# A change to a kernel

A Trainium2 kernel in Tile. Each change is traced through the code before it is run; then its result is given, and at the end why.

## The inputs

From the reference program:

~~~python
D_MODEL = 1024
BATCH = 1
SEQ = 256
DEPTH = 2
HEAD_DIM = 64
NSA_HEADS = 8
NSA_KV_HEADS = 2
NSA_GROUP = NSA_HEADS // NSA_KV_HEADS
MOBA_HEADS = 8
MIX_WIDTH = (NSA_HEADS + MOBA_HEADS) * HEAD_DIM
ROT_DIM = HEAD_DIM // 4
ROPE_THETA = 500000.0
CMP_LEN = 32
CMP_STRIDE = 16
CMP_HIDDEN = 256
SLC_BLOCK = 64
SLC_TOPN = 16
WINDOW = 512
MOBA_BLOCK = 256
MOBA_TOPK = 3
Q_BLOCK = 128
SLC_CHUNK = 128
MOBA_CHUNK = 32
D_FF = 2816
EPS = 1e-6
NEG = -1e30
FORCE_BONUS = 1e4
NSA_Q_COLS = NSA_HEADS * HEAD_DIM
NSA_KV_COLS = 3 * 2 * NSA_KV_HEADS * HEAD_DIM
NSA_GATE_COLS = NSA_HEADS * 3
MOBA_COLS = 3 * MOBA_HEADS * HEAD_DIM
IN_COLS = NSA_Q_COLS + NSA_KV_COLS + NSA_GATE_COLS + MOBA_COLS
kernel_name = "hymba_nsa_moba_macaron"
_drawn_inputs = setup_inputs
def setup_inputs(seed: int = 0) -> dict:
    key = jax.random.key(seed)
    ks = jax.random.split(key, 19)
    def w(k, shape, fan_in):
        return jax.random.normal(k, shape, jnp.float32) * fan_in ** -0.5
    def gain(k, shape):
        return 1.0 + 0.02 * jax.random.normal(k, shape, jnp.float32)
    return {
        "x": jax.random.normal(ks[0], (BATCH, SEQ, D_MODEL), jnp.float32),
        "norm_ffn1": gain(ks[1], (DEPTH, D_MODEL)),
        "w_ffn1_gate": w(ks[2], (DEPTH, D_MODEL, D_FF), D_MODEL),
        "w_ffn1_up": w(ks[3], (DEPTH, D_MODEL, D_FF), D_MODEL),
        "w_ffn1_down": w(ks[4], (DEPTH, D_FF, D_MODEL), D_FF),
        "norm_mix": gain(ks[5], (DEPTH, D_MODEL)),
        "w_in": w(ks[6], (DEPTH, D_MODEL, IN_COLS), D_MODEL),
        "pos_ck": 0.1 * jax.random.normal(ks[7], (DEPTH, CMP_LEN, HEAD_DIM), jnp.float32),
        "w_ck1": w(ks[8], (DEPTH, CMP_LEN * HEAD_DIM, CMP_HIDDEN), CMP_LEN * HEAD_DIM),
        "w_ck2": w(ks[9], (DEPTH, CMP_HIDDEN, HEAD_DIM), CMP_HIDDEN),
        "pos_cv": 0.1 * jax.random.normal(ks[10], (DEPTH, CMP_LEN, HEAD_DIM), jnp.float32),
        "w_cv1": w(ks[11], (DEPTH, CMP_LEN * HEAD_DIM, CMP_HIDDEN), CMP_LEN * HEAD_DIM),
        "w_cv2": w(ks[12], (DEPTH, CMP_HIDDEN, HEAD_DIM), CMP_HIDDEN),
        "w_out": w(ks[13], (DEPTH, MIX_WIDTH, D_MODEL), MIX_WIDTH),
        "norm_ffn2": gain(ks[14], (DEPTH, D_MODEL)),
        "w_ffn2_gate": w(ks[15], (DEPTH, D_MODEL, D_FF), D_MODEL),
        "w_ffn2_up": w(ks[16], (DEPTH, D_MODEL, D_FF), D_MODEL),
        "w_ffn2_down": w(ks[17], (DEPTH, D_FF, D_MODEL), D_FF),
        "norm_final": gain(ks[18], (D_MODEL,)),
    }
def setup_inputs(seed=0):
    import zlib
    import numpy as np
    out = dict(_drawn_inputs(seed))
    spreads = {}
    factors = {'norm_ffn1': 4.442,
     'norm_mix': 5.672,
     'pos_ck': 8.0,
     'norm_ffn2': 5.092,
     'norm_final': 8.443,
     'pos_cv': 4.621}
    for name, (base, spread) in spreads.items():
        noise = np.random.default_rng([zlib.crc32(name.encode()), seed]).standard_normal(out[name].shape)
        drawn = base * np.exp(spread * noise) if base else spread * noise
        out[name] = __import__('jax').numpy.asarray(drawn.astype(out[name].dtype))
    for name, factor in factors.items():
        out[name] = (out[name] * factor).astype(out[name].dtype)
    return out
~~~

## The kernel

This version passes the check below. Parts that the changes do not touch are left out, as marked.

~~~python
from contextlib import ExitStack
import numpy as np
import concourse.bass as bass
from concourse import mybir
from concourse._compat import with_exitstack
F32 = mybir.dt.float32
BF16 = mybir.dt.bfloat16
F32R = mybir.dt.float32r
I32 = mybir.dt.int32
AF = mybir.ActivationFunctionType
OP = mybir.AluOpType
AX = mybir.AxisListType
D, S, L, DH = 1024, 256, 2, 64
FF = 2816
KT = D // 128
NJ = FF // 128
EPS = 1e-6
TAIL = 4
WARM = 24
LAG = 3
NEG = -1e30
FLOOR = -9e29
ROT = 16
THETA = 500000.0
NC_, CS, CL = 15, 16, 32
GCOL = 280
MOBA0 = 512 + 768 + 24
NORMS = [("norm_ffn1", 0), ("norm_mix", 0), ("norm_ffn2", 0),
         ("norm_ffn1", 1), ("norm_mix", 1), ("norm_ffn2", 1), ("norm_final", None)]
PHASES = [("ffn1", 0), ("mix", 0), ("ffn2", 0), ("ffn1", 1), ("mix", 1), ("ffn2", 1)]
# ... lines 31 to 48 left out
V_SPLIT = [(0, 3), (3, 6), (6, 8)]
def unit_cols(u):
    if u[0] == "v":
        a, b = V_SPLIT[u[3]]
        return (b - a) * GCOL
    return 1024
def all_units(phases):
    return [u for ph, l in phases for u in phase_units(ph, l)]
def pair_cols(base, a, b):
    return [(base + a * DH, base + (a + 1) * DH), (base + b * DH, base + (b + 1) * DH)]
ROWS = [None] * DH
for _d in range(ROT // 2):
    ROWS[8 * _d], ROWS[8 * _d + 4] = _d, _d + ROT // 2
_rest = iter(range(ROT, DH))
ROWS = [next(_rest) if r is None else r for r in ROWS]
def unit_data(u, w):
    kind, what, l, i = u
    if kind in ("gate", "up"):
        a = w[f"w_{what}_{kind}"][l][:, i * 128:(i + 1) * 128]
        return a.reshape(KT, 128, 128).transpose(1, 0, 2)
    if kind == "down":
        return w[f"w_{what}_down"][l][i * 128:(i + 1) * 128]
    if kind == "in":
        if what == "q":
            cols = pair_cols(0, i, 4 + i)
        elif what == "kv":
            cols = [(512 + i * 128, 512 + (i + 1) * 128)]
        else:
            base = MOBA0 + (512 if what == "mk" else 0)
            cols = [(base + i * 128, base + (i + 1) * 128)]
        a = np.concatenate([w["w_in"][l][:, s:e] for s, e in cols], axis=1)
        if what != "kv" or i in (2, 4):
            a = a.reshape(D, 2, DH)[:, :, ROWS].reshape(D, 128)
        return a.reshape(KT, 128, 128).transpose(1, 0, 2)
    if kind == "v":
        a0, b0 = V_SPLIT[i]
        m = w["w_in"][l]
        a = np.concatenate([m[:, 512 + 384:512 + 512], m[:, 512 + 640:512 + 768], m[:, 1280:1304]], axis=1)
        return a.reshape(KT, 128, GCOL)[a0:b0].transpose(1, 0, 2)
    if kind == "mv":
        a = w["w_in"][l][:, MOBA0 + 1024:MOBA0 + 1536]
        return a.reshape(KT, 128, 512)[2 * i:2 * i + 2].transpose(1, 0, 2)
    if kind == "out":
        m = w["w_out"][l]
# ... lines 93 to 96 left out
def constants():
    half = ROT // 2
    inv = np.power(np.float32(THETA), -(np.arange(0, ROT, 2, dtype=np.float32) / np.float32(ROT))).astype(np.float32)
    ang = np.arange(S, dtype=np.float32)[:, None] * inv[None, :]
    cos, sin = np.cos(ang).astype(np.float32), np.sin(ang).astype(np.float32)
    C = np.ones((128, S), np.float32)
    Sg = np.zeros((128, S), np.float32)
    for h in range(2):
        for d in range(half):
            C[h * 64 + 8 * d] = C[h * 64 + 8 * d + 4] = cos[:, d]
            Sg[h * 64 + 8 * d] = -sin[:, d]
# ... lines 108 to 131 left out
CONST = constants()
# ... lines 133 to 136 left out
CONST_COLS = _o
# ... lines 138 to 141 left out
SMALL_COLS = _o
def small_data(w):
    parts = []
    for l in range(L):
        pos = np.stack([w[n][l].reshape(16, 128) for n in ("pos_ck", "pos_cv")])
        parts.append(pos.transpose(2, 0, 1).reshape(128, 32))
        k2 = w["w_ck2"][l][:, ROWS].reshape(2, 128, 1, 64)
        parts.append(np.concatenate([k2, k2], axis=2).transpose(1, 0, 2, 3).reshape(128, 256))
        parts.append(w["w_cv2"][l].reshape(2, 128, 64).transpose(1, 0, 2).reshape(128, 128))
    parts.append(w["x"][0].reshape(2, 128, D).transpose(1, 0, 2).reshape(128, 2 * D))
    return np.ascontiguousarray(np.concatenate(parts, axis=1))
def gain_data(w):
    g = [w[n] if l is None else w[n][l] for n, l in NORMS]
    return np.ascontiguousarray(np.stack([a.reshape(KT, 128) for a in g]).transpose(2, 0, 1).reshape(128, 56))
def compress_data(w):
    a = np.stack([w["w_ck1"], w["w_cv1"]], axis=1).reshape(L, 2, 4, 4, 128, 256)
    return np.ascontiguousarray(a.transpose(0, 2, 4, 1, 3, 5))
class Stream:
    def __init__(self, nc, dram, units, raw_pool, hl_pool, n_raw, n_hl):
        self.nc, self.dram, self.units = nc, dram, units
        self.raw_pool, self.raw_free = raw_pool, n_raw
        self.hl_pool, self.hl_free = hl_pool, n_hl
        self.off, o = [], 0
        for u in units:
            self.off.append(o)
            o += 128 * unit_cols(u)
        self.raw, self.parts, self.waiting = {}, {}, None
        self.at_dma = self.at_split = self.at_use = 0
    def loads(self, n=99):
        while n and self.raw_free and self.at_dma < len(self.units):
            i = self.at_dma
            c = unit_cols(self.units[i])
            t = self.raw_pool.tile([128, 1024], F32, name="wraw")
            for a, b in self.pieces(i):
                src = bass.AP(tensor=self.dram.tensor, offset=self.dram.offset + self.off[i] + a,
                              ap=[[c, 128], [1, b - a]])
                self.last = self.nc.sync.dma_start(t[:, a:b], src).ins
            self.raw[i] = t
            self.raw_free -= 1
            self.at_dma += 1
            n -= 1
    def pieces(self, i):
        c = unit_cols(self.units[i])
        return [(0, c // 2), (c // 2, c)] if i < 2 else [(0, c)]
    def split(self, n=1, reserve=0, pool=False):
        while n and self.at_split < len(self.units) and self.hl_free > reserve:
            i = self.at_split
            self.loads()
            if i not in self.raw:
                self.low()
                self.loads()
            c = unit_cols(self.units[i])
            raw = self.raw.pop(i)
            hi = self.hl_pool.tile([128, 1024], F32R, name="whi")
            lo = self.hl_pool.tile([128, 1024], F32R, name="wlo")
            for a, b in self.pieces(i):
                self.nc.scalar.copy(hi[:, a:b], raw[:, a:b])
            self.low()
            self.waiting = (i, c, raw, hi, lo, self.nc.gpsimd if pool else self.nc.vector)
            self.hl_free -= 1
            self.at_split += 1
            n -= 1
    def low(self):
        if self.waiting:
            i, c, raw, hi, lo, eng = self.waiting
            self.waiting = None
            eng.tensor_sub(lo[:, :c], raw[:, :c], hi[:, :c].bitcast(F32))
            self.parts[i] = (hi, lo)
            self.raw_free += 1
            self.loads()
    def pump(self, n=9, reserve=1, pool=False):
        self.split(n, reserve, pool)
    def use(self, *expect):
        i = self.at_use
        u = self.units[i]
        assert u == expect or u[:1] + u[2:] == expect, (u, expect)
        self.at_use += 1
        while i not in self.parts:
            if self.waiting and self.waiting[0] == i:
                self.low()
                break
            before = self.at_split
            self.split(1)
            assert self.at_split > before, "no room to split a block that is due"
        return i, self.parts[i]
    def done(self, i):
        self.parts.pop(i)
        self.hl_free += 1
@with_exitstack
def trunk(ctx, tc, xin, wst, w1st, gains, glast, cst, small, out, phases=PHASES, n_raw=5, n_hl=7):
    nc = tc.nc
    V, A, G, T = nc.vector, nc.scalar, nc.gpsimd, nc.tensor
    base = ctx.enter_context(tc.tile_pool(name="base", bufs=1))
    rawp = ctx.enter_context(tc.tile_pool(name="raw", bufs=n_raw))
    hlp = ctx.enter_context(tc.tile_pool(name="hl", bufs=n_hl))
    mp = ctx.enter_context(tc.tile_pool(name="mix", bufs=1))
    ps = ctx.enter_context(tc.tile_pool(name="ps", bufs=1, space=bass.MemoryType.PSUM))
    st = Stream(nc, wst, all_units(phases), rawp, hlp, n_raw, n_hl)
    def load_aside(dst, src):
        with tc.issue_after(st.last):
            nc.sync.dma_start(dst, src)
    BUFS = {"A": 4, "B": 2, "C": 1, "D": 1}
    def bank(tag):
        return ps.tile([128, 512], F32, name="ps" + tag, tag="ps" + tag, bufs=BUFS[tag])
    X = base.tile([128, 2, D], F32, name="X")
    XF = mp.tile([128, KT, S], F32, name="XF", tag="KM", bufs=1)
    g_t = base.tile([128, 56], F32, name="g")
    ones = base.tile([128, 1], F32, name="ones")
    warm = base.tile([128, 1], F32, name="warm")
    sm_t = base.tile([128, SMALL_COLS], F32, name="small")
    cs_t = base.tile([128, CONST_COLS], F32, name="const")
    V.memset(ones, 1.0)
    zero = base.tile([128, 256], BF16, name="zero")
    V.memset(zero, 0.0)
    idle = bank("A")
    for _ in range(WARM):
        T.matmul(idle[:, :256], zero[:, :128], zero, start=True, stop=True)
    nc.scalar.dma_start(XF[:, :2], xin[:, :2])
    nc.scalar.dma_start(g_t, gains)
    A.activation(warm, ones, AF.Square)
    st.loads(1)
    for k in range(2, KT, 2):
        nc.sync.dma_start(XF[:, k:k + 2], xin[:, k:k + 2])
    st.loads()
    nc.scalar.dma_start(cs_t[:, :128], cst[:, :128])
    def con(n):
        a, c = CONST_AT[n]
        return cs_t[:, a:a + c]
    def sml(n):
        a, c = SMALL_AT[n]
        return sm_t[:, a:a + c]
    ident = con("ident")
    gcol = g_t.rearrange("p (n k) -> p n k", n=7)
    SW = base.tile([128, 4, S], F32, name="SW")
    KC = base.tile([128, 32], F32, name="KC")
    G.memset(SW, 0.0)
    G.memset(KC, 0.0)
    state = {}
    def x_split(d, ni, eng, src):
        xh, g = state["xh"][:, d], gcol[:, ni, d:d + 1]
        if eng is A:
            A.activation(xh, src, AF.Copy, scale=g)
        else:
            V.tensor_scalar(xh, src, g, None, op0=OP.mult)
        V.scalar_tensor_tensor(state["xl"][:, d], src, g, xh.bitcast(F32), op0=OP.mult, op1=OP.subtract)
    def x_new():
        state["xh"] = base.tile([128, KT, S], F32R, name="xh")
        state["xl"] = base.tile([128, KT, S], F32R, name="xl")
    def half_of(h):
        return slice(h * 512, (h + 1) * 512)
    def x_turn(i, h):
        if h == 0:
            x_new()
        for d0 in (4 * h, 4 * h + 2):
            b = bank("A")
            for d in (d0, d0 + 1):
                for t in range(2):
                    o = (d - d0) * S + t * 128
                    T.transpose(b[:, o:o + 128], X[:, t, d * 128:(d + 1) * 128], ident)
            for d in (d0, d0 + 1):
                x_split(d, i, A, b[:, (d - d0) * S:(d - d0 + 1) * S])
    def x_add(h, o):
        if h == 0:
            state["sq"] = base.tile([128, 2, 2], F32, name="sq", bufs=2)
        for t in range(2):
            V.tensor_add(X[:, t, half_of(h)], X[:, t, half_of(h)], o[t, h])
        for t in range(2):
            q = mp.tile([128, 512], F32, name="sqt", tag="P", bufs=3)
            A.activation(q, X[:, t, half_of(h)], AF.Square, accum_out=state["sq"][:, h, t:t + 1])
    def x_norm():
        sq = state["sq"]
        G.tensor_add(sq[:, 0], sq[:, 0], sq[:, 1])
        state["rs"] = inv_rms(sq[:, 0], G)
    def x_start():
        x_new()
        sq = state["sq"] = mp.tile([128, 2, S], F32, name="sqacc", tag="P", bufs=3)
        for d in range(KT):
            x_split(d, 0, V if d in (1, 3, 6) else A, XF[:, d])
        G.tensor_mul(sq, XF[:, :2], XF[:, :2])
        for d in range(2, KT, 2):
            q = mp.tile([128, 2, S], F32, name="sqt", tag="P", bufs=3)
            if d == 2:
                G.tensor_mul(q, XF[:, d:d + 2], XF[:, d:d + 2])
            else:
                A.activation(q, XF[:, d:d + 2], AF.Square)
            G.tensor_add(sq, sq, q)
    def last_add(t, h, o):
        if (t, h) == (0, 0):
            state["sq"] = base.tile([128, 2, 2], F32, name="sq", bufs=2)
            state["yg"] = mp.tile([128, 2, D], F32, name="yg", tag="mixn", bufs=1)
        x = X[:, t, half_of(h)]
        V.tensor_add(x, x, o[t, h])
        q = mp.tile([128, 512], F32, name="sqt", tag="P", bufs=3)
        A.activation(q, x, AF.Square, accum_out=state["sq"][:, t, h:h + 1])
        V.tensor_mul(state["yg"][:, t, half_of(h)], x, state["gain"][:, half_of(h)])
    def last_norm(t):
        sq, yg = state["sq"], state["yg"]
        V.tensor_add(sq[:, t, :1], sq[:, t, :1], sq[:, t, 1:])
        rs = inv_rms(sq[:, t, :1], V)
        for h in range(2):
            y = yg[:, t, half_of(h)]
            if h:
                V.tensor_scalar(y, y, rs, None, op0=OP.mult)
            else:
                A.activation(y, y, AF.Copy, scale=rs)
            (nc.scalar, nc.sync)[h].dma_start(out[t * 128:(t + 1) * 128, half_of(h)], y)
    INV = -3.0 / 16
    def inv_rms(ss, eng):
        n = ss.shape[-1]
        v = base.tile([128, 2, 2], F32, name="nv", bufs=2)[:, :, :n]
        y = base.tile([128, 2], F32, name="ny", bufs=2)[:, :n]
        t = base.tile([128, 2], F32, name="nt", bufs=2)[:, :n]
        u = base.tile([128, 2], F32, name="nu", bufs=2)[:, :n]
        def plus_times(o, a, c, b, scale):
            if eng is V:
                V.scalar_tensor_tensor(o, a, c, b, op0=OP.add, op1=OP.mult)
            else:
                G.tensor_scalar(u, a, c, scale, op0=OP.add, op1=OP.mult)
                G.tensor_mul(o, u, b)
        eng.tensor_scalar(v[:, 0], ss, 1.0 / D, EPS, op0=OP.mult, op1=OP.add)
        eng.tensor_scalar(y.bitcast(I32), v[:, 0].bitcast(I32), -0.5, float(0x5F3759DF), op0=OP.mult, op1=OP.add)
        eng.tensor_scalar(v[:, 1], v[:, 0], 9.0 / 64, None, op0=OP.mult)
        eng.tensor_mul(t, y, y)
        eng.tensor_mul(t, t, v[:, 0])
        plus_times(t, t, -10.0 / 3, t, 1.0)
        plus_times(y, t, 5.0, y, 1.0)
        eng.tensor_mul(t, y, y)
        eng.tensor_mul(t, t, v[:, 1])
        plus_times(y, t, -3.0, y, INV)
        return y
    def norm_start():
        b = bank("D")
        sq = state["sq"]
        G.tensor_add(sq[:, 0], sq[:, 0], sq[:, 1])
        for blk in range(2):
            T.matmul(b[:, blk:blk + 1], sq[:, 0, blk * 128:(blk + 1) * 128], ones, start=True, stop=True)
        ss = base.tile([128, 2], F32, name="ss")
        V.tensor_copy(ss, b[:, :2])
        state["rs"] = inv_rms(ss, G)
    def norm_bcast(half):
        b = bank("D")
        for blk in range(2):
            T.matmul(b[:, blk * 128:(blk + 1) * 128],
                     state["rs"][:, blk:blk + 1].to_broadcast([128, 128]), ident, start=True, stop=True)
        r = base.tile([128, S], F32, name="rbc")
        A.copy(r, b[:, :S])
        state["rbc"] = r
        if half:
            r5 = base.tile([128, S], F32, name="rbc5")
            A.activation(r5, b[:, :S], AF.Copy, scale=0.5)
            state["rbc5"] = r5
    def load_gain():
        state["gain"] = mp.tile([128, D], F32, name="gain", tag="KM", bufs=1)
        load_aside(state["gain"], bass.AP(tensor=glast.tensor, offset=glast.offset, ap=[[0, 128], [1, D]]))
        V.tensor_scalar(state["gain"], state["gain"], INV, None, op0=OP.mult)
    def three(o, hi, lo, xh, xl, first, last):
        T.matmul(o, hi, xh, start=first, stop=False, skip_group_check=True)
        T.matmul(o, hi, xl, start=False, stop=False, skip_group_check=True)
        T.matmul(o, lo, xh, start=False, stop=last, skip_group_check=True)
    def across(o, t, parts, hi, lo, first, last):
        c = slice(t * 128, (t + 1) * 128)
        T.matmul(o, parts[:, 0, c], hi, start=first, stop=False, skip_group_check=True)
        T.matmul(o, parts[:, 1, c], hi, start=False, stop=False, skip_group_check=True)
        T.matmul(o, parts[:, 0, c], lo, start=False, stop=last, skip_group_check=True)
    def blk128(t, k):
        return t[:, k * 128:(k + 1) * 128]
    def feature_pair(o, us, interleave=False, by_part=False, late=None):
        xh, xl = state["xh"], state["xl"]
        if by_part:
            for i, u in enumerate(us):
                hi, lo = u[1]
                for n in range(KT + 2 * LAG):
                    for p, (w, x) in enumerate(((hi, xh), (hi, xl), (lo, xh))):
                        k = n - p * LAG
                        if 0 <= k < KT:
                            T.matmul(o[:, i * S:(i + 1) * S], blk128(w, k), x[:, k], start=i == p == k == 0,
                                     stop=p == 2 and k == KT - 1, skip_group_check=True)
                st.done(u[0])
            return
        order = [(k, i) for k in range(KT) for i in range(len(us))] if interleave else \
                [(k, i) for i in range(len(us)) for k in range(KT)]
        for n, (k, i) in enumerate(order):
            if late and n == 4:
                late()
            hi, lo = us[i][1]
            three(o[:, i * S:(i + 1) * S], blk128(hi, k), blk128(lo, k), xh[:, k], xl[:, k], n == 0, k == KT - 1)
        for u in us:
            st.done(u[0])
    def ffn(pi, name, l):
        nxt = pi + 1
        gu_tags = ["B", "B", "C", "D"]
        pend = {}
        H = {}
        def gu(j):
            b = bank(gu_tags[j % 4])
            u0 = st.use("gate", name, l, j)
            u1 = st.use("up", name, l, j)
            feature_pair(b, [u0, u1], interleave=j == 0 and pi > 0, by_part=j == 0 and pi == 0,
                         late=state.pop("late", None))
            pend[j] = b
        def evac(j):
            b = pend.pop(j)
            n = 0 if j == NJ - 1 else 1
            s = mp.tile([128, S], F32, name="hs", tag="PT", bufs=5)
            hp = mp.tile([128, 2, S], F32R, name="hp", tag="qs", bufs=6)
            hh, hl = hp[:, 0], hp[:, 1]
            V.tensor_mul(s, b[:, :S], state["rbc"])
            A.activation(s, s, AF.Silu)
            G.tensor_mul(s, s, state["rbc5"])
            st.split(n)
            V.tensor_mul(s, s, b[:, S:])
            A.copy(hh, s)
            st.split(n)
            V.tensor_sub(hl, s, hh.bitcast(F32))
            st.split(3 - 2 * n)
            H[j] = hp
        acc = {}
        last = nxt == len(phases)
        def down(j, u, t, h):
            if j == 0:
                acc[t, h] = bank("A")
            hi, lo = u[1]
            across(acc[t, h], t, H[j], hi[:, half_of(h)], lo[:, half_of(h)], j == 0, j == NJ - 1)
        def down_all(j):
            u = st.use("down", name, l, j)
            for h in range(2):
                for t in range(2):
                    down(j, u, t, h)
            st.done(u[0])
            del H[j]
        def down_tail():
            js = range(NJ - TAIL, NJ)
            us = {j: st.use("down", name, l, j) for j in js}
            if last:
                for t in range(2):
                    for h in range(2):
                        for j in js:
                            down(j, us[j], t, h)
                        last_add(t, h, acc)
                    last_norm(t)
            else:
                for h in range(2):
                    for j in js:
                        if h == 1 and j == NJ - TAIL // 2:
                            x_turn(nxt, 0)
                        for t in range(2):
                            down(j, us[j], t, h)
                    x_add(h, acc)
                def late():
                    x_turn(nxt, 1)
                    x_norm()
                state["late"] = late
            for j in js:
                st.done(us[j][0])
                del H[j]
        for p in range(NJ // 2):
            gu(2 * p)
            if p == 0:
                if pi == 0:
                    norm_start()
                st.split(1)
                gu(1)
                norm_bcast(True)
                evac(0)
                evac(1)
# ... lines 507 to 509 left out
            evac(2 * p + 1)
            for j in (2 * p - 2, 2 * p - 1) if p < NJ // 2 - 2 else ():
                down_all(j)
            if pi == 0 and p == 2:
                load_aside(cs_t[:, 128:], cst[:, 128:])
                load_aside(sm_t, small[:, :SMALL_COLS])
                load_aside(X.rearrange("p t d -> p (t d)"), small[:, SMALL_COLS:])
            if last:
                if p == 4:
                    load_gain()
            elif phases[nxt][0] == "mix" and p >= 5 and p < 9:
                load_w1(l, p - 5)
            st.split(1)
# ... lines 523 to 525 left out
    def load_w1(l, p):
        if p == 0:
            a = mp.tile([128, 2, 2, 1024], F32, name="W1a", tag="KM", bufs=1)
            state["w1"] = [a[:, 0], a[:, 1]]
        else:
            tag = "mixn" if p == 2 else "late"
            if p >= 2:
                state["w1"].append(mp.tile([128, 2, 1024], F32, name="W1" + tag, tag=tag, bufs=1))
        load_aside(state["w1"][p], w1st[l, p].rearrange("p v i f -> p v (i f)"))
    def mixer(pi, l):
        nxt = pi + 1
        RW = lambda n: mp.tile([128, 4, S], F32, name=n, tag="rw", bufs=3)
        xh, xl = state["xh"], state["xl"]
        def feature_one(o, u, first):
            hi, lo = u[1]
            for k in range(KT):
                three(o, blk128(hi, k), blk128(lo, k), xh[:, k], xl[:, k], first and k == 0, k == KT - 1)
            st.done(u[0])
        def rope_begin(b, raw, sw, ro, ctab):
            src = b.rearrange("p (a t) -> p a t", a=2)
            A.copy(raw, src)
            A.dma_start(sw[0:128:8], raw[4:128:8])
            A.dma_start(sw[4:128:8], raw[0:128:8])
            V.tensor_mul(ro, src, ctab[:, None, :].to_broadcast([128, 2, S]))
        def rope_end(sw, ro, stab):
            G.tensor_mul(sw, sw, stab[:, None, :].to_broadcast([128, 2, S]))
            G.tensor_add(ro, ro, sw)
        QS = {}
        def stack_q(src, key):
            t = mp.tile([128, 2, S], F32R, name="qs", tag="qs", bufs=6)
            A.copy(t[0:64, 0], src[0:64])
            A.copy(t[64:128, 1], src[64:128])
            V.tensor_sub(t[64:128, 0], src[0:64], t[0:64, 0].bitcast(F32))
            V.tensor_sub(t[0:64, 1], src[64:128], t[64:128, 1].bitcast(F32))
            QS[key] = t
        W1 = state.pop("w1")
        HID = bank("C")
        def compress(p):
            w = W1[p].rearrange("p v (i f) -> p v i f", i=4)
            for i2 in range(0, 4, 2):
                for par in range(2):
                    for kv in range(2):
                        i = 4 * p + i2 + par
                        r0 = kv * 64 + par * 32
                        T.matmul(HID[r0:r0 + 32, :S], Fk[kv][:, i, :], w[:, kv, i2 + par, :],
                                 start=i < 2, stop=i >= 14)
        KK = [mp.tile([128, 2, 2, 2, 128], F32R, name=f"KK{g}", bufs=1) for g in range(2)]
        half = (slice(0, 64), slice(64, 128))
        def stack_k():
            for g in range(2):
                src = rotk[half[g]].rearrange("p a (b t) -> p b a t", b=2)
                A.copy(KK[g][half[g], 0], src)
                V.tensor_sub(KK[g][half[g], 1], src, KK[g][half[g], 0].bitcast(F32))
        def repeat_k():
            for g in range(2):
                A.dma_start(KK[g][half[1 - g]].bitcast(F32), KK[g][half[g]].bitcast(F32))
        vb = []
        def nsa_v(i):
            a, e = V_SPLIT[i]
            if i == 0:
                vb.extend([bank("A"), bank("A")])
            u = st.use("v", l, i)
            hi, lo = u[1]
            for k in range(a, e):
                c = slice((k - a) * GCOL, (k - a + 1) * GCOL)
                for blk in range(2):
                    t = slice(blk * 128, blk * 128 + 128)
                    o = vb[blk][:, :GCOL]
                    T.matmul(o, xh[:, k, t], hi[:, c], start=k == 0, stop=False, skip_group_check=True)
                    T.matmul(o, xl[:, k, t], hi[:, c], start=False, stop=False, skip_group_check=True)
                    T.matmul(o, xh[:, k, t], lo[:, c], start=False, stop=k == KT - 1, skip_group_check=True)
            st.done(u[0])
            st.pump()
        A.activation(warm, ones, AF.Exp)
        b0 = bank("A")
        feature_pair(b0, [st.use("in", l, 0), st.use("in", l, 1)], interleave=True,
                     late=state.pop("late"))
        Fk = [mp.tile([128, 16, 32], F32, name=f"F{kv}", tag="F", bufs=2) for kv in range(2)]
        for kv in range(2):
            G.memset(Fk[kv][:, :, 31], 0.0)
            a, c = SMALL_AT[f"pos{l}"]
            G.tensor_copy(Fk[kv][:, :, 30], sm_t[:, a + kv * 16:a + kv * 16 + 16])
        st.pump()
        rawq, rotq, rawk = RW("rawq"), RW("rotq"), RW("rawk")
        rotk = rawk[:, 2:4]
        b1 = bank("A")
        feature_one(b1[:, :S], st.use("in", l, 0), True)
        st.pump()
        rs = state["rs"]
        rs8 = mp.tile([128, 2], F32, name="rs8", bufs=2)
        nrs = mp.tile([128, 2], F32, name="nrs", bufs=2)
        G.tensor_scalar(rs8, rs, DH ** -0.5, None, op0=OP.mult)
        G.tensor_scalar(nrs, rs, -1.0, None, op0=OP.mult)
        feature_one(b1[:, S:], st.use("in", l, 1), False)
        rope_begin(b1, rawq[:, 0:2], SW[:, 0:2], rotq[:, 0:2], con("C"))
        st.pump()
        b2 = bank("A")
        feature_one(b2[:, :S], st.use("in", l, 2), True)
        norm_bcast(False)
        rbc = state["rbc"]
        CK = mp.tile([128, S], F32, name="CK", bufs=1)
        SK = mp.tile([128, S], F32, name="SK", bufs=1)
        G.tensor_mul(CK, con("C"), rbc)
        G.tensor_mul(SK, con("Sg"), rbc)
        st.pump()
        feature_one(b2[:, S:], st.use("in", l, 4), False)
        for kv in range(2):
            for g in range(2):
                src = b0[g * 64:(g + 1) * 64, kv * S:(kv + 1) * S]
                rb = rbc[g * 64:(g + 1) * 64]
                for par in range(2):
                    def blocks(a):
                        return bass.AP(tensor=a.tensor, offset=a.offset + par, ap=[list(a.ap[0]), [2, 16], [16, NC_]])
                    V.tensor_mul(Fk[kv][par * 64:(par + 1) * 64, :, g * NC_:(g + 1) * NC_], blocks(src), blocks(rb))
        rope_begin(b2, rawk[:, 0:2], SW[:, 2:4], rotk, CK)
        st.pump()
        b3 = bank("A")
        feature_one(b3[:, :S], st.use("in", l, 2), True)
        compress(0)
        rope_end(SW[:, 0:2], rotq[:, 0:2], con("Sg"))
        for r in (0, 1):
            stack_q(rotq[:, r], r)
        st.pump()
        feature_one(b3[:, S:], st.use("in", l, 3), False)
        compress(1)
        rope_begin(b3, rawq[:, 2:4], SW[:, 0:2], rotq[:, 2:4], con("C"))
# ... lines 652 to 660 left out
        hid = mp.tile([128, S], F32, name="hid", tag="PT", bufs=5)
        A.copy(hid, HID[:, :S])
        nsa_v(2)
        cmp_ = {}
        def c_hidden():
            b = bank("A")
            for ft in range(2):
                T.matmul(b[:, ft * 64:(ft + 1) * 64], hid[:, ft * 128:(ft + 1) * 128], con("sel"), start=True, stop=True)
            hxt = mp.tile([128, 2, 128], F32, name="hxt", tag="PT", bufs=5)
            hx, ht = hxt[:, 0], hxt[:, 1]
            A.copy(hx, b[:, :128])
            G.tensor_mul(ht, hx, hx)
            G.tensor_scalar(ht, ht, 0.044715, 1.0, op0=OP.mult, op1=OP.add)
            G.tensor_mul(ht, ht, hx)
            A.activation(ht, ht, AF.Tanh, scale=float(np.sqrt(2 / np.pi)))
            G.tensor_scalar(ht, ht, 0.5, 0.5, op0=OP.mult, op1=OP.add)
            gh = mp.tile([128, 2, 5, 32], F32, name="gh", tag="PT", bufs=5)
# ... lines 678 to 683 left out
        def c_kv():
            gh = cmp_["gh"]
            b = bank("A")
            w2k = sml(f"w2k{l}").rearrange("p (f c) -> p f c", f=2)
            w2v = sml(f"w2v{l}").rearrange("p (f c) -> p f c", f=2)
# ... lines 689 to 695 left out
            VC = late[:, 1536:].rearrange("p (a d) -> p a d", a=8)
# ... lines 697 to 699 left out
        def c_scores():
            b = bank("A")
            for blk in range(2):
                for r in range(4):
                    c = (blk * 4 + r) * 32
                    T.matmul(b[:, c:c + 32], rawq[:, r, blk * 128:(blk + 1) * 128], KC, start=True, stop=True)
            P = mp.tile([128, 2, 8, 16], F32, name="Pc", bufs=1)
            m = mp.tile([128, 2, 8], F32, name="mc", bufs=1)
# ... lines 708 to 718 left out
        def c_normalize():
            P, m = cmp_["p"], cmp_["m"]
            V.tensor_reduce(m, P, axis=AX.X, op=OP.add)
            V.reciprocal(m, m)
            for blk in range(2):
                g = GT[:, 1 - blk].rearrange("p (g r t) -> p r g t", g=2, r=4)[:, :, :, 0]
                mv = m[:, blk].rearrange("p (r g) -> p r g", r=4)
                V.scalar_tensor_tensor(mv, mv, 1.0, g, op0=OP.min, op1=OP.mult)
            flat = P.rearrange("p b h n -> p (b h) n")
            mb = m.rearrange("p b h -> p (b h)")[:, :, None].to_broadcast([128, 16, 16])
            V.tensor_mul(flat, flat, mb)
        def c_transpose():
            b = bank("A")
            P = cmp_["p"]
            for blk in range(2):
                T.transpose(b[:, blk * 128:(blk + 1) * 128], P[:, blk].rearrange("p h n -> p (h n)"), ident)
            t = mp.tile([128, S], F32, name="PcT", bufs=1)
            A.copy(t, b[:, :S])
            cmp_["pT"] = t
        PR, PT = {}, {}
        m0, m1 = con("mask")[:, 128:], con("mask")
        def softmax(key, s1, s0, nb, gates):
            P = mp.tile([128, 3, 2, 128], F32, name="P", tag="P", bufs=3)[:, :, :nb]
            m = mp.tile([128, 2, nb], F32, name=f"mx{nb}", bufs=3)
            nm = mp.tile([128, 2, nb], F32, name=f"nm{nb}", bufs=3)
            sm = mp.tile([128, 2, nb], F32, name=f"sm{nb}", bufs=3)
# ... lines 745 to 753 left out
        def normalize(key):
            P, sm, nb, gates = PR[key]
            V.reciprocal(sm, sm)
            if gates is None:
                V.tensor_scalar(sm, sm, 1.0, None, op0=OP.min)
            else:
                V.scalar_tensor_tensor(sm, sm, 1.0, gates, op0=OP.min, op1=OP.mult)
            for r in range(nb):
                G.tensor_mul(P[:, 0:2, r], P[:, 0:2, r], sm[:, 0, r:r + 1, None].to_broadcast([128, 2, 128]))
                G.tensor_mul(P[:, 2, r], P[:, 2, r], sm[:, 1, r:r + 1].to_broadcast([128, 128]))
        def transpose_p(key, tag):
            P, _, nb, _ = PR.pop(key)
            for r in range(nb):
                b = bank(tag)
                for o, s in ((0, 2), (1, 0), (2, 1)):
                    T.transpose(b[:, o * 128:(o + 1) * 128], P[:, s, r], ident)
                t = mp.tile([128, 384], F32, name="PT", tag="PT", bufs=5)
                A.copy(t, b[:, :384])
                PT[key, r] = t
        def pv(o, va, vb_, ta, tb, start):
            for i, (v, t) in enumerate(((va, ta), (vb_, tb))):
                T.matmul(o[i * 64:(i + 1) * 64, :S], v(0), t[:, :S], start=start, stop=False, skip_group_check=True)
            for i, (v, t) in enumerate(((va, ta), (vb_, tb))):
                T.matmul(o[i * 64:(i + 1) * 64, 128:S], v(1), t[:, S:], start=False, stop=True, skip_group_check=True)
        def mix_out(o, parts):
            A.copy(parts[:, 0], o[:, :S])
            V.tensor_sub(parts[:, 1], o[:, :S], parts[:, 0].bitcast(F32))
        def nsa_s(h):
            r, g = divmod(h, 2)
            q = QS[r]
            s1, s0 = bank("B"), bank("C")
            for p in range(2):
                T.matmul(s1, q[:, g, 128:], KK[g][:, p].rearrange("p b r t -> p (b r t)"), start=p == 0, stop=p == 1)
            for p in range(2):
                T.matmul(s0[:, :S], q[:, g, :128], KK[g][:, p, 0].rearrange("p r t -> p (r t)"),
                         start=p == 0, stop=p == 1)
            c = g * 12 + r * 3 + 1
            softmax(h, s1.rearrange("p (b r t) -> p b r t", b=2, r=2), s0[:, :S].rearrange("p (r t) -> p r t", r=2),
                    2, GT[:, :, c:c + 2])
        def nsa_t(h):
            transpose_p(h, "A")
        def nsa_pv(r):
            o = bank("D")
            for br in range(2):
                def v(g):
                    return lambda k: VN[:, k, br * 128 + g * 64:br * 128 + g * 64 + 64]
                pv(o, v(0), v(1), PT.pop((2 * r, br)), PT.pop((2 * r + 1, br)), br == 0)
            T.matmul(o[:, :S], cmp_["vc"][:, r], cmp_["pT"], start=False, stop=True, skip_group_check=True)
            mix_out(o, mxn[:, r])
        KM = mp.tile([128, 4, 2, 2, S], F32R, name="KM", tag="KM", bufs=1)
        late = mp.tile([128, 2048], F32, name="late", tag="late", bufs=1)
        VN = late[:, :512].rearrange("p (b c) -> p b c", b=2)
        MV = late[:, 512:1536].rearrange("p (b c) -> p b c", b=2)
        cur, ends, stacks, reps = {}, [], [], []
        def m_feat(which, i):
            if i == 0:
                cur["rot"] = RW("rot" + which)
            if i % 2 == 0:
                cur["b"] = bank("A")
            feature_one(cur["b"][:, (i % 2) * S:(i % 2 + 1) * S], st.use("in", l, i), i % 2 == 0)
            if i % 2 == 1:
                h = i // 2
                raw = mp.tile([128, 2, S], F32, name="mraw", tag="F", bufs=2)
                tabs = (CK, SK) if which == "mk" else (con("C"), con("Sg"))
                sw, ro = SW[:, 2 * h:2 * h + 2], cur["rot"][:, 2 * h:2 * h + 2]
                rope_begin(cur["b"], raw, sw, ro, tabs[0])
                ends.append((which, h, sw, ro, tabs[1]))
            st.pump()
        def m_end():
            e = ends.pop(0)
            rope_end(*e[2:])
            stacks.append(e[:2] + e[3:4])
        def m_stack():
            which, h, ro = stacks.pop(0)
            if which == "mq":
                for a in range(2):
                    stack_q(ro[:, a], ("m", 2 * h + a))
                return
            K = KM[:, 2 * h:2 * h + 2]
            for a in range(2):
                A.copy(K[half[a], :, a, 0], ro[half[a]])
                V.tensor_sub(K[half[a], :, a, 1], ro[half[a]], K[half[a], :, a, 0].bitcast(F32))
            reps.append(K)
        def m_repeat():
            K = reps.pop(0)
            for a in range(2):
                A.dma_start(K[half[1 - a], :, a].bitcast(F32), K[half[a], :, a].bitcast(F32))
        def m_v(i):
            if i == 0:
                cur["vb"] = [bank("A"), bank("A")]
            u = st.use("mv", l, i)
            hi, lo = u[1]
            for k in (2 * i, 2 * i + 1):
                c = slice((k % 2) * 512, (k % 2 + 1) * 512)
                for blk in range(2):
                    t = slice(blk * 128, blk * 128 + 128)
                    o = cur["vb"][blk]
                    T.matmul(o, xh[:, k, t], hi[:, c], start=k == 0, stop=False, skip_group_check=True)
                    T.matmul(o, xl[:, k, t], hi[:, c], start=False, stop=False, skip_group_check=True)
                    T.matmul(o, xh[:, k, t], lo[:, c], start=False, stop=k == KT - 1, skip_group_check=True)
            st.done(u[0])
            st.pump()
            if i == 3:
                for blk in range(2):
                    A.activation(MV[:, blk], cur["vb"][blk], AF.Copy, scale=rs[:, blk:blk + 1])
        GT = mp.tile([128, 2, 24], F32, name="GT", bufs=1)
        for blk in range(2):
            A.activation(GT[:, 1 - blk], vb[blk][:, S:GCOL], AF.Exp, scale=nrs[:, blk:blk + 1])
        V.tensor_scalar(GT, GT, 1.0, None, op0=OP.add)
# ... lines 863 to 865 left out
        mxn = mp.tile([128, 4, 2, S], F32R, name="mixn", tag="mixn", bufs=1)
# ... lines 867 to 914 left out
        def mix_part(k):
            return mxn[:, k] if k < 4 else mxm[(k - 4) // 2][:, k % 2]
        wo = {}
        def out_block(k, t, h):
            if k not in wo:
                wo[k] = st.use("out", l, k)
            if k == 0:
                acc[t, h] = bank("A")
            hi, lo = wo[k][1]
            across(acc[t, h], t, mix_part(k), hi[:, half_of(h)], lo[:, half_of(h)], k == 0, k == 7)
        def moba_s(h):
            i, a = divmod(h, 2)
            q = QS["m", i]
            s = bank("B")
            for o, t in ((0, 1), (256, 0)):
                for p in range(2):
                    T.matmul(s[:, o:o + S], q[:, a, t * 128:(t + 1) * 128], KM[:, i, a, p], start=p == 0, stop=p == 1)
            softmax(("m", h), s[:, :S].rearrange("p (b r t) -> p b r t", b=2, r=1),
                    s[:, S:S + 128].rearrange("p (r t) -> p r t", r=1), 1, None)
        def moba_t(h):
            transpose_p(("m", h), "C")
        def moba_pv(i):
            o = bank("D")
            def v(a):
                return lambda k: MV[:, k, (2 * i + a) * 64:(2 * i + a + 1) * 64]
            pv(o, v(0), v(1), PT.pop((("m", 2 * i), 0)), PT.pop((("m", 2 * i + 1), 0)), True)
            mix_out(o, mix_part(4 + i))
        def part(k, e):
            for t in range(2):
                out_block(k, t, e)
            if e:
                st.done(wo[k][0])
            st.pump()
        normalize(7)
# ... lines 949 to 1009 left out
        for k in (6, 7):
            st.done(wo[k][0])
        def late():
            x_turn(nxt, 1)
            x_norm()
        state["late"] = late
    st.split(1, pool=True)
    st.low()
    x_start()
    st.split(n_hl - 1)
    for pi, (ph, l) in enumerate(phases):
        if ph == "mix":
            mixer(pi, l)
        else:
            ffn(pi, ph, l)
def layout(w, phases=PHASES):
    a = {}
    a["in_x"] = np.ascontiguousarray(w["x"][0].T.reshape(KT, 128, S).transpose(1, 0, 2))
    units = all_units(phases)
    flat = np.empty(sum(128 * unit_cols(u) for u in units), np.float32)
# ... lines 1030 to 1041 left out
def kernel(**inputs):
# ... lines 1043 to 1045 left out
    arrays = layout({n: np.asarray(v) for n, v in inputs.items()})
    nc = bacc.Bacc("TRN2", target_bir_lowering=False, num_devices=1)
    args = [nc.dram_tensor(n, a.shape, mybir.dt.from_np(a.dtype), kind="ExternalInput").ap()
            for n, a in arrays.items()]
    args.append(nc.dram_tensor("out_x", (S, D), F32, kind="ExternalOutput").ap())
    with tile.TileContext(nc, schedule_with_timeline_sim=True) as tc:
        trunk(tc, *args)
    r = run_bass_kernel_spmd(nc, [arrays], core_ids=[0])
    return r.results[0]["out_x"].reshape(1, S, D)
~~~

## The check

Each version is built for the chip and then run in the instruction-level simulator with its race detector on. The run must end, and the outputs must be finite and agree with the reference within bounds. A version can fail by a data race, a semaphore race, a deadlock, NaN or inf, wrong values, a read of memory that it has not written, or a refusal by the build. The simulator fills memory that was never written with NaN and refuses most reads of bytes that still belong to an earlier tile. Tile gives a tile its slot at its first write; tiles of one tag take their slots in the order in which the code first writes them, while other ready work may be reordered; a deadlock over slots is found when the kernel is built.

## Change 1, to the kernel above

~~~diff
--- before.py
+++ after.py
@@ -285,8 +285,8 @@
             V.tensor_scalar(xh, src, g, None, op0=OP.mult)
         V.scalar_tensor_tensor(state["xl"][:, d], src, g, xh.bitcast(F32), op0=OP.mult, op1=OP.subtract)
     def x_new():
-        state["xh"] = base.tile([128, KT, S], F32R, name="xh")
-        state["xl"] = base.tile([128, KT, S], F32R, name="xl")
+        state["x2"] = x2 = base.tile([128, KT, 2, S], F32R, name="x2")
+        state["xh"], state["xl"] = x2[:, :, 0], x2[:, :, 1]
     def half_of(h):
         return slice(h * 512, (h + 1) * 512)
     def x_turn(i, h):
@@ -370,7 +370,7 @@
         plus_times(y, t, -3.0, y, INV)
         return y
     def norm_start():
-        b = bank("D")
+        b = bank("A")
         sq = state["sq"]
         G.tensor_add(sq[:, 0], sq[:, 0], sq[:, 1])
         for blk in range(2):
@@ -379,7 +379,7 @@
         V.tensor_copy(ss, b[:, :2])
         state["rs"] = inv_rms(ss, G)
     def norm_bcast(half):
-        b = bank("D")
+        b = bank("A" if half else "D")
         for blk in range(2):
             T.matmul(b[:, blk * 128:(blk + 1) * 128],
                      state["rs"][:, blk:blk + 1].to_broadcast([128, 128]), ident, start=True, stop=True)
@@ -405,54 +405,72 @@
         T.matmul(o, parts[:, 0, c], lo, start=False, stop=last, skip_group_check=True)
     def blk128(t, k):
         return t[:, k * 128:(k + 1) * 128]
-    def feature_pair(o, us, interleave=False, by_part=False, late=None):
+    def feature_pair(o, us, late=None):
         xh, xl = state["xh"], state["xl"]
-        if by_part:
+        for k in range(KT):
+            if late and k == 2:
+                late()
             for i, u in enumerate(us):
                 hi, lo = u[1]
-                for n in range(KT + 2 * LAG):
-                    for p, (w, x) in enumerate(((hi, xh), (hi, xl), (lo, xh))):
-                        k = n - p * LAG
-                        if 0 <= k < KT:
-                            T.matmul(o[:, i * S:(i + 1) * S], blk128(w, k), x[:, k], start=i == p == k == 0,
-                                     stop=p == 2 and k == KT - 1, skip_group_check=True)
-                st.done(u[0])
-            return
-        order = [(k, i) for k in range(KT) for i in range(len(us))] if interleave else \
-                [(k, i) for i in range(len(us)) for k in range(KT)]
+                three(o[:, i * S:(i + 1) * S], blk128(hi, k), blk128(lo, k), xh[:, k], xl[:, k], k == i == 0,
+                      k == KT - 1)
+        for u in us:
+            st.done(u[0])
+    def wide(o, hi, lo, k, first, last):
+        x = state["x2"][:, k]
+        T.matmul(o, hi, x.rearrange("p a t -> p (a t)"), start=first, stop=last, skip_group_check=True)
+        T.matmul(o[:, S:], lo, x[:, 0], start=False, stop=last, skip_group_check=True)
+    def wide_pair(os, us, late=None):
+        order = [(k, i) for k in range(KT) for i in range(2)] if late else [(k, i) for i in range(2) for k in range(KT)]
         for n, (k, i) in enumerate(order):
             if late and n == 4:
                 late()
             hi, lo = us[i][1]
-            three(o[:, i * S:(i + 1) * S], blk128(hi, k), blk128(lo, k), xh[:, k], xl[:, k], n == 0, k == KT - 1)
+            wide(os[i], blk128(hi, k), blk128(lo, k), k, k == 0, k == KT - 1)
         for u in us:
+            st.done(u[0])
+    def first_pair(os, us):
+        xh, xl = state["xh"], state["xl"]
+        for o, u in zip(os, us):
+            hi, lo = u[1]
+            for n in range(KT + 2 * LAG):
+                for p, (w, x, c) in enumerate(((hi, xh, 0), (hi, xl, S), (lo, xh, S))):
+                    k = n - p * LAG
+                    if 0 <= k < KT:
+                        T.matmul(o[:, c:c + S], blk128(w, k), x[:, k], start=p == k == 0,
+                                 stop=p != 1 and k == KT - 1, skip_group_check=True)
             st.done(u[0])
     def ffn(pi, name, l):
         nxt = pi + 1
-        gu_tags = ["B", "B", "C", "D"]
+        gu_tags = ["BB", "CD"]
         pend = {}
         H = {}
         def gu(j):
-            b = bank(gu_tags[j % 4])
+            b = [bank(t) for t in gu_tags[j % 2]]
             u0 = st.use("gate", name, l, j)
             u1 = st.use("up", name, l, j)
-            feature_pair(b, [u0, u1], interleave=j == 0 and pi > 0, by_part=j == 0 and pi == 0,
-                         late=state.pop("late", None))
+            if j == 0 and pi == 0:
+                first_pair(b, [u0, u1])
+            else:
+                wide_pair(b, [u0, u1], late=state.pop("late", None))
             pend[j] = b
         def evac(j):
             b = pend.pop(j)
             n = 0 if j == NJ - 1 else 1
-            s = mp.tile([128, S], F32, name="hs", tag="PT", bufs=5)
+            s = mp.tile([128, 2, S], F32, name="hs", tag="PT", bufs=5)
+            g, u = s[:, 0], s[:, 1]
             hp = mp.tile([128, 2, S], F32R, name="hp", tag="qs", bufs=6)
             hh, hl = hp[:, 0], hp[:, 1]
-            V.tensor_mul(s, b[:, :S], state["rbc"])
-            A.activation(s, s, AF.Silu)
-            G.tensor_mul(s, s, state["rbc5"])
+            for o, d in zip(b, (g, u)):
+                V.tensor_add(d, o[:, :S], o[:, S:])
+            G.tensor_mul(g, g, state["rbc"])
+            A.activation(g, g, AF.Silu)
+            G.tensor_mul(g, g, state["rbc5"])
             st.split(n)
-            V.tensor_mul(s, s, b[:, S:])
-            A.copy(hh, s)
+            V.tensor_mul(g, g, u)
+            A.copy(hh, g)
             st.split(n)
-            V.tensor_sub(hl, s, hh.bitcast(F32))
+            V.tensor_sub(hl, g, hh.bitcast(F32))
             st.split(3 - 2 * n)
             H[j] = hp
         acc = {}
@@ -598,8 +616,7 @@
             st.pump()
         A.activation(warm, ones, AF.Exp)
         b0 = bank("A")
-        feature_pair(b0, [st.use("in", l, 0), st.use("in", l, 1)], interleave=True,
-                     late=state.pop("late"))
+        feature_pair(b0, [st.use("in", l, 0), st.use("in", l, 1)], late=state.pop("late"))
         Fk = [mp.tile([128, 16, 32], F32, name=f"F{kv}", tag="F", bufs=2) for kv in range(2)]
         for kv in range(2):
             G.memset(Fk[kv][:, :, 31], 0.0)
~~~

### Trace

1. The hunks, in order:
   - `x_new`: one tile `x2` [128, 8, 2, 256] F32R in `base` replaces `xh` and `xl`, which become views of it.
   - `norm_start`: tag D becomes A.
   - `norm_bcast`: tag A when `half`, D otherwise.
   - `feature_pair`: always interleaved, with `late` called at k == 2.
   - `wide`, `wide_pair`, `first_pair`: new, one PSUM bank per gate or up block.
   - `gu`: two banks, from "BB" or "CD".
   - `evac`: `hs` becomes [128, 2, 256] in tag PT, and two `V.tensor_add` read the banks.
   - Mixer: the call of `feature_pair` loses its `interleave` argument.

2. `x_new`. The new tile takes 8·2·256·4 = 16384 bytes per partition, the old pair 2·8192. `x2[:, :, 0]` has shape [128, 8, 256], so `xh[:, d]` is a run of 256 and `xh[:, k, t]` a run of 128. `x_split` writes both halves through `state["xh"][:, d]` and `state["xl"][:, d]` before any matmul on that d. Is a reader of the old tile issued after the new tile's first write? The old `xh` and `xl` were also renewed together in `x_turn(i, 0)`, after the last `gu`, so the lifetimes are the same.

3. `wide`, first trip k=0: `T.matmul(o, hi, x...)` with start=True clears the bank's bits and writes 512 columns: hi·xh in 0..255 and hi·xl in 256..511. The moving operand is 512 wide, contiguous, and fits one bank. The `lo` matmul has start=False and adds lo·xh into 256..511, whose bits are now set. A middle trip k=4 adds to both halves. At k=7 the first matmul has stop=True and the second still adds. Does that lose the last term? The Trainium skill (PSUM) says `last_mm` behaves as 0x0, and these calls carry `skip_group_check=True`. The sum of the two halves is the wanted product.

4. `first_pair`: n=0 has p=0, k=0, start=True on columns 0..255, which clears the whole bank's bits. At n=3, p=1, k=0 writes columns 256..511 with bits clear, so it overwrites. At n=6, p=2, k=0 adds there. The last trip, n=13, has p=2, k=7. No second start clears a live sum, since each unit has its own bank.

5. `feature_pair`: `k == i == 0` starts once, and i=1 finds clear bits and overwrites its columns. `late` at k=2 comes after four triples, as n == 4 did. It writes d = 4..7, which are read only from k=4. `wide_pair` with late interleaves, so n=4 is also k=2. Both orders are sound.

6. Slots over PSUM. `gu(0)` takes B, B and `gu(1)` takes C, D. Could `norm_bcast(True)` wait on D, held by `gu(1)` until an evac? It now takes A, so that cycle is absent. In A, `idle`, the `norm_start` bank, the `norm_bcast` bank and the transposes of `x_turn` are each released by their own readers before the four accumulators need them. `gu(2)` needs the two B banks, whose readers sit in `evac(0)`, issued already. `gu(3)` needs C and D, freed by `evac(1)`. The order around lines 507 to 509 is left out. The mixer's `norm_bcast(False)` takes D after `evac(21)`.

7. SBUF. Tag PT held 5·1536 = 7680 bytes (`PT` has 384 columns). It now holds 5·2048 = 10240, which is 2560 more.
   - Streams: 20480 + 57344 = 77824.
   - Base without the constants, in bytes: 8192+224+64+3328+512+4096+128+16384+64+256+32+2048 = 35328.
   - Mix: 16384+8192+8192+9216+10240+12288+12288+8192+4096+2048+128+2304+576 = 94144.
   - The sum is 207296 before the constants, against about 212992 usable. The visible constants (`ident`, `C`, `Sg`, `mask`, `sel`) come to about 960 columns, 3840 bytes, giving about 211136. `CONST_COLS` and further tiles are left out, so the total cannot be closed. It is tight, but no overflow shows.

8. `evac`, operands. The old line was `V.tensor_mul(s, b[:, :S], state["rbc"])`, with one input in PSUM and one in SBUF. The new line is `V.tensor_add(d, o[:, :S], o[:, S:])`, where `o` comes from `bank(t)`, a tile of the pool `ps` in PSUM. Are both tensor inputs in PSUM? `zip(b, (g, u))` gives o = b[0], then b[1], both banks, and both operands are slices of that bank. The Trainium skill (PSUM) states that a VectorE instruction may take at most one tensor input from PSUM. Given two, trn2 reads the second as zeros and reports no error. The exceptions are pointer scalars and the match pairs, and neither applies. So the add is not a legal operand pair, and it is met in `evac(0)` of the first phase, twice for each of the 22 blocks in every FFN.

9. If it did run, columns 256..511 would count as zero. Each gate and up value would be only hi·xh, without hi·xl + lo·xh. The result would be finite, at the precision of the rounded operands alone. That loss is exactly what the split exists to prevent.

10. The rest of `evac`: `G.tensor_mul(g, g, state["rbc"])` reads SBUF only, so GpSimd touches no PSUM. `u` is not multiplied by `rbc` on its own, because `rbc5` supplies that factor with the half, as before. `hs` is written by the adds before its reads.

11. Weighing. Accumulation, slots and lifetimes close. The SBUF sum is tight and open. The certain fault is the pair of PSUM inputs in `V.tensor_add(d, o[:, :S], o[:, S:])`, present on every schedule. A build for the chip is expected to refuse an operand pair that the hardware cannot read. If nothing refuses it, wrong values follow from the dropped half.

Verdict before the run: the build refuses it (chance of passing: 12 in 100).

### Result

The version was refused by the build.

~~~text
AssertionError: tensor_tensor: in0 and in1 cannot both be in PSUM; an instruction reads at most one non-scalar input from PSUM (copy one to SBUF first)
  line 1069, in kernel: trunk(tc, *args)
  line 1041, in trunk: ffn(pi, ph, l)
  line 523, in ffn: evac(0)
  line 465, in evac: V.tensor_add(d, o[:, :S], o[:, S:])
~~~

## Trying a fix

Step 8 found this fault: in0 and in1 of the message are `o[:, :S]` and `o[:, S:]` at line 465, reached from `evac(0)` at line 523. A repair must stage one half of each bank in SBUF; no other printed VectorE line pairs PSUM inputs.

~~~diff
--- before.py
+++ after.py
@@ -463,5 +463,6 @@
             hh, hl = hp[:, 0], hp[:, 1]
             for o, d in zip(b, (g, u)):
-                V.tensor_add(d, o[:, :S], o[:, S:])
+                A.copy(d, o[:, S:])
+                V.tensor_add(d, o[:, :S], d)
             G.tensor_mul(g, g, state["rbc"])
             A.activation(g, g, AF.Silu)
~~~

Each add now reads one PSUM half and `d`, which ScalarE filled from the other half; Tile orders the copy before the add. No tile is added and the banks are still freed inside `evac`, so no slot cycle appears. The remaining risk is space: step 7 counts 207296 bytes before constants against about 212992, and `CONST_COLS` is left out. An overflow may have been hidden, but the visible constants fit, so passing is likely. Chance of passing: 77 in 100.

The patched version passed the check.

The run confirms that the build accepts the staged add and that values, slots and space hold; the patched version was not run on a chip. The patch cures the fault: every sum keeps both terms. It adds one ScalarE copy per bank, which the add has to wait for. Staging `o[:, :S]` instead would also keep to the rule. So would one `V.tensor_reduce` that sums both halves as a single PSUM input, so the forecast's claim that a repair must stage a half was too strict. No run tested either. The forecast's remark on space rested on the left-out `CONST_COLS`.

## Why change 1 failed

The rule is that a VectorE instruction may take at most one tensor input from PSUM; the Trainium skill's PSUM page gives it, and the builder asserts it. Before the change `V.tensor_mul(s, b[:, :S], state["rbc"])` and `V.tensor_mul(s, s, b[:, S:])` kept to it: each paired one PSUM half with a tile in SBUF.

The trace in hindsight. The forecast of a refusal was right, by the real cause; step 8 decided it, by following `o` back to `bank(t)`. Recounted: 14 trips of n in `first_pair`, the last with p=2, k=7; 2560 more bytes for PT; 77824 + 35328 + 94144 = 207296 bytes. The constants in step 7 (about 960 columns) rested partly on left-out widths, and step 6 left the order around left-out lines open. Step 6 also lets `idle` be released by its readers, but no printed line reads that bank: its last accesses are its own matmuls. The patched version keeps the same tiles, tags and matmuls, so it settles for this check that the space fits, that the banks do not deadlock and that the early `stop` in `wide` is accepted. Step 9's values were not run.

To carry over. When a change spreads one result over two halves of a PSUM bank, trace both tensor inputs of the VectorE instruction that joins them back to their pool: at most one may be in PSUM.
